# Moving the attention q and gate transposes from TensorE to VectorE block transposes with a DRAM round trip, with chunk order, buffer offsets and waits rearranged

A Trainium2 kernel in raw Bass, reviewed for correctness before it was run.

## The reference

~~~python
import jax, jax.numpy as jnp
from jax import lax
import numpy as np
D_MODEL = 2048
BATCH = 1
SEQ = 256
DEPTH = 1
CHUNK = 64
EPS = 1e-6
POOL_WIDTH = 1024
POOL_WINDOWS = (2, 4, 8, 16)
N_POOL_GROUPS = 4
POOL_GROUP = POOL_WIDTH // N_POOL_GROUPS
N_Q_HEADS = 16
N_KV_HEADS = 4
HEAD_DIM = 64
ATTN_WIDTH = N_Q_HEADS * HEAD_DIM
KV_WIDTH = N_KV_HEADS * HEAD_DIM
WINDOW = 128
WINDOW_CHUNKS = WINDOW // CHUNK
CONV_WIDTH = 1024
CONV_KERNEL = 31
N_BRANCHES = 3
IN_SPLITS = (POOL_WIDTH, POOL_WIDTH, ATTN_WIDTH, KV_WIDTH, KV_WIDTH, ATTN_WIDTH,
             CONV_WIDTH, CONV_WIDTH, CONV_WIDTH, N_BRANCHES * D_MODEL)
IN_WIDTH = 2 * POOL_WIDTH + 2 * ATTN_WIDTH + 2 * KV_WIDTH + 3 * CONV_WIDTH + N_BRANCHES * D_MODEL
kernel_name = "hybrid_pool_swa_conformer_parallel"
def rms_norm(x, g):
    xf = x.astype(jnp.float32)
    y = xf * lax.rsqrt(jnp.mean(xf * xf, axis=-1, keepdims=True) + EPS)
    return y.astype(x.dtype) * g
def layer_norm(x, g, b):
    xf = x.astype(jnp.float32)
    mu = jnp.mean(xf, axis=-1, keepdims=True)
    var = jnp.mean(jnp.square(xf - mu), axis=-1, keepdims=True)
    return ((xf - mu) * lax.rsqrt(var + EPS)).astype(x.dtype) * g + b
def multiscale_pool(u, pool_w, pool_scale):
    B, S, _ = u.shape
    ug = u.astype(jnp.float32).reshape(B, S, N_POOL_GROUPS, POOL_GROUP)
    cs = jnp.cumsum(ug, axis=1)
    t = jnp.arange(S)
    means = []
    for gi, w in enumerate(POOL_WINDOWS):
        c_g = cs[:, :, gi]
        prev = jnp.pad(c_g, ((0, 0), (w, 0), (0, 0)))[:, :S]
        cnt = jnp.minimum(t + 1, w).astype(jnp.float32)[None, :, None]
        means.append((c_g - prev) / cnt)
    mixed = (jnp.stack(means, axis=2) - ug).astype(u.dtype)
    y = jnp.einsum('bsgc,gcd->bsgd', mixed, pool_w)
    return y.reshape(B, S, POOL_WIDTH) * pool_scale
def window_attention(q, k, v, sink):
    B, S = q.shape[:2]
    nc = S // CHUNK
    grp = N_Q_HEADS // N_KV_HEADS
    qc = q.reshape(B, nc, CHUNK, N_KV_HEADS, grp, HEAD_DIM)
    pad = WINDOW_CHUNKS * CHUNK
    def band(t):
        tp = jnp.pad(t, ((0, 0), (pad, 0), (0, 0), (0, 0)))
        tp = tp.reshape(B, nc + WINDOW_CHUNKS, CHUNK, N_KV_HEADS, HEAD_DIM)
        return jnp.concatenate([tp[:, i:i + nc] for i in range(WINDOW_CHUNKS + 1)], axis=2)
    kb, vb = band(k), band(v)
    s = jnp.einsum('bnqhgd,bnkhd->bnhgqk', qc, kb).astype(jnp.float32) * (HEAD_DIM ** -0.5)
    n_keys = (WINDOW_CHUNKS + 1) * CHUNK
    key_chunk = jnp.arange(nc)[:, None] - WINDOW_CHUNKS + jnp.arange(n_keys)[None, :] // CHUNK
    valid = (key_chunk >= 0)[None, :, None, None, None, :]
    s = jnp.where(valid, s, -jnp.inf)
    sk = sink.astype(jnp.float32).reshape(1, 1, N_KV_HEADS, grp, 1, 1)
    m = jnp.maximum(jnp.max(s, axis=-1, keepdims=True), sk)
    p = jnp.exp(s - m)
    denom = jnp.sum(p, axis=-1, keepdims=True) + jnp.exp(sk - m)
    p = (p / denom).astype(v.dtype)
    o = jnp.einsum('bnhgqk,bnkhd->bnqhgd', p, vb)
    return o.reshape(B, S, ATTN_WIDTH)
def conformer_conv(a, b, dw, dw_b, ln_g, ln_b, pw):
    g = a * jax.nn.sigmoid(b)
    gp = jnp.pad(g, ((0, 0), (CONV_KERNEL - 1, 0), (0, 0)))
    y = lax.conv_general_dilated(gp, dw[:, None, :], window_strides=(1,), padding='VALID',
                                 dimension_numbers=('NWC', 'WIO', 'NWC'),
                                 feature_group_count=CONV_WIDTH) + dw_b
    y = jax.nn.silu(layer_norm(y, ln_g, ln_b))
    return y @ pw
def setup_inputs(seed: int = 0) -> dict:
    key = jax.random.key(seed)
    ks = jax.random.split(key, 20)
    f32 = jnp.float32
    def nrm(k, shape, scale):
        return jax.random.normal(k, shape, f32) * scale
    L, D = DEPTH, D_MODEL
    return {
        "x": nrm(ks[0], (BATCH, SEQ, D), 1.0),
        "c": nrm(ks[1], (BATCH, D), 1.0),
        "norm_g": 1.0 + nrm(ks[2], (L, D), 0.05),
        "w_ada": nrm(ks[3], (L, D, 3 * D), 0.5 * D ** -0.5),
        "b_ada": nrm(ks[4], (L, 3 * D), 0.01),
        "w_in": nrm(ks[5], (L, D, IN_WIDTH), D ** -0.5),
        "pool_w": nrm(ks[6], (L, N_POOL_GROUPS, POOL_GROUP, POOL_GROUP), POOL_GROUP ** -0.5),
        "pool_scale": 1.0 + nrm(ks[7], (L, POOL_WIDTH), 0.1),
        "attn_sink": nrm(ks[8], (L, N_Q_HEADS), 1.0),
        "conv_dw": nrm(ks[9], (L, CONV_KERNEL, CONV_WIDTH), CONV_KERNEL ** -0.5),
        "conv_dw_b": nrm(ks[10], (L, CONV_WIDTH), 0.01),
        "conv_ln_g": 1.0 + nrm(ks[11], (L, CONV_WIDTH), 0.05),
        "conv_ln_b": nrm(ks[12], (L, CONV_WIDTH), 0.01),
        "conv_pw": nrm(ks[13], (L, CONV_WIDTH, CONV_WIDTH), CONV_WIDTH ** -0.5),
        "w_branch_pool": nrm(ks[14], (L, POOL_WIDTH, D), POOL_WIDTH ** -0.5),
        "w_branch_attn": nrm(ks[15], (L, ATTN_WIDTH, D), ATTN_WIDTH ** -0.5),
        "w_branch_conv": nrm(ks[16], (L, CONV_WIDTH, D), CONV_WIDTH ** -0.5),
        "w_out": nrm(ks[17], (L, D, D), D ** -0.5),
        "final_g": 1.0 + nrm(ks[18], (D,), 0.05),
    }
def reference(x, c, norm_g, w_ada, b_ada, w_in, pool_w, pool_scale, attn_sink, conv_dw, conv_dw_b,
              conv_ln_g, conv_ln_b, conv_pw, w_branch_pool, w_branch_attn, w_branch_conv, w_out,
              final_g):
    B, S, _ = x.shape
    split_idx = np.cumsum(IN_SPLITS)[:-1].tolist()
    c_act = jax.nn.silu(c)
    for l in range(DEPTH):
        mod = c_act @ w_ada[l] + b_ada[l]
        shift, scale, gate = jnp.split(mod, 3, axis=-1)
        h = rms_norm(x, norm_g[l]) * (1 + scale[:, None]) + shift[:, None]
        proj = h @ w_in[l]
        pool_u, pool_z, q, k, v, attn_z, conv_a, conv_b, conv_z, gates = jnp.split(proj, split_idx, axis=-1)
        y_pool = multiscale_pool(pool_u, pool_w[l], pool_scale[l]) * jax.nn.silu(pool_z)
        y_attn = window_attention(q.reshape(B, S, N_Q_HEADS, HEAD_DIM),
                                  k.reshape(B, S, N_KV_HEADS, HEAD_DIM),
                                  v.reshape(B, S, N_KV_HEADS, HEAD_DIM),
                                  attn_sink[l]) * jax.nn.silu(attn_z)
        y_conv = conformer_conv(conv_a, conv_b, conv_dw[l], conv_dw_b[l], conv_ln_g[l], conv_ln_b[l],
                                conv_pw[l]) * jax.nn.silu(conv_z)
        g_pool, g_attn, g_conv = jnp.split(jax.nn.sigmoid(gates), 3, axis=-1)
        merged = (g_pool * (y_pool @ w_branch_pool[l])
                  + g_attn * (y_attn @ w_branch_attn[l])
                  + g_conv * (y_conv @ w_branch_conv[l]))
        x = x + gate[:, None] * (merged @ w_out[l])
    return rms_norm(x, final_g)
_drawn_inputs = setup_inputs
def setup_inputs(seed=0):
    import zlib
    import numpy as np
    out = dict(_drawn_inputs(seed))
    spreads = {}
    factors = {'norm_g': 6.072,
     'b_ada': 8.0,
     'pool_scale': 5.814,
     'attn_sink': 8.0,
     'conv_dw_b': 64.0,
     'conv_ln_g': 49.522,
     'conv_ln_b': 200.0}
    for name, (base, spread) in spreads.items():
        noise = np.random.default_rng([zlib.crc32(name.encode()), seed]).standard_normal(out[name].shape)
        drawn = base * np.exp(spread * noise) if base else spread * noise
        out[name] = __import__('jax').numpy.asarray(drawn.astype(out[name].dtype))
    for name, factor in factors.items():
        out[name] = (out[name] * factor).astype(out[name].dtype)
    return out
~~~

## The kernel before

This version passed the check below.

Parts that the change does not touch are left out, as marked.

~~~python
import concourse.bass as bass
from concourse import mybir
from contextlib import ExitStack
P = 128
D_MODEL, SEQ = 2048, 256
TH = SEQ // P
KT = D_MODEL // P
COLS = 512
PK = 4
RING = 4
EPS = 1e-6
BRANCH = 1024
BT = BRANCH // P
TAPS = 31
HEADS, KV_HEADS, HEAD_DIM = 16, 4, 64
GROUP = HEADS // KV_HEADS
CHUNK = 64
WINDOWS = (2, 4, 8, 16)
PAD = 16
SLOT = TAPS - 1 + SEQ
COL_POOL_U, COL_POOL_Z, COL_Q, COL_KV, COL_ATTN_Z = 0, 1024, 2048, 3072, 3584
COL_CONV_A, COL_CONV_B, COL_CONV_Z, COL_GATES = 4608, 5632, 6656, 7680
MASKED = -1e30
V_NORM_G, V_B_ADA, V_POOL_SCALE, V_DW_B, V_LN_G, V_LN_B, V_ROWS = 0, 16, 48, 56, 64, 72, 80
CHUNKS = [("a0", 4), ("b0", 4), ("a1", 4), ("b1", 4), ("u0", 4), ("u1", 4), ("zp0", 4), ("zp1", 4),
          ("gp0", 4), ("gp1", 4), ("bp0", 2), ("bp1", 2), ("gp2", 4), ("gp3", 4), ("bp2", 2), ("bp3", 2),
          ("za0", 4), ("kv", 4), ("q0", 4), ("q1", 4), ("za1", 4), ("ga0", 4), ("ga1", 4), ("zc0", 4), ("zc1", 4),
          ("ba0", 2), ("ba1", 2), ("ga2", 4), ("ga3", 4), ("ba2", 2), ("ba3", 2), ("pw0", 2), ("pw1", 2),
          ("gc0", 4), ("gc1", 4), ("bc0", 2), ("bc1", 2), ("gc2", 4), ("gc3", 4), ("bc2", 2), ("bc3", 2),
          ("o0", 4), ("o1", 4), ("o2", 4), ("o3", 4)]
OPEN = ("a0", "b0", "a1", "b1", "u0", "u1", "zp0")
QUARTERS = 4
WIDTH = len(OPEN)
OPENING = WIDTH * QUARTERS
STAY = 2
NUM, CHUNK_OF, END = {}, {}, {}
# ... lines 37 to 46 left out
M_END = _m
LOADS = [(_kind, 0, _i) for _kind in ("scale", "shift") for _i in range(4)]
# ... lines 49 to 53 left out
GATE_AFTER = (112, 113, 115, 116, 118, 119, 121, 122, 124, 125, 127, 128, 130, 131, 133, 134)
# ... lines 55 to 58 left out
LOAD_OF = {load: g for g, load in enumerate(LOADS)}
RAWS = 6
SLOT_OF, BEFORE = [], []
# ... lines 62 to 71 left out
def landed(g):
    return sum((32 if by_heads(load) else 16) for s, load in zip(SLOT_OF[:g + 1], LOADS) if s == SLOT_OF[g])
def shifts(g):
    return sum(load[0] == "shift" for load in LOADS[:g + 1])
def raws(g):
    return g + 1 - shifts(g)
HALVED = (1, WIDTH - 2, WIDTH - 1, WIDTH)
TAPS_AT = {m: 4 for m in range(27, 89)}
QUAD = 32
TURNS = ("glu0", "u0", "u1", "glu1")
def program(nc, a, out):
    F32 = mybir.dt.float32
    F32R = mybir.dt.float32r
    ALU = mybir.AluOpType
    ACT = mybir.ActivationFunctionType
    AX = mybir.AxisListType.X
    SHARE = 1280
    base = 16512
    KB = 1024
    def at(name, shape, dt, offset):
        return nc.alloc_sbuf_tensor_at(name, shape, dt, offset=base + offset)
    act_h = at("act_h", [P, KT, SEQ], F32R, 0)
# ... lines 94 to 124 left out
    k_chan = at("k_chan", [P, KV_HEADS // 2, SEQ], F32, 140 * KB)
    q_chan = at("q_chan", [P, 2, GROUP, SEQ], F32, 144 * KB)
    probs = at("probs", [P, GROUP * SEQ], F32, 152 * KB)
    probs_t = at("probs_t", [P, 2, COLS], F32, 156 * KB)
    zs_attn = at("zs_attn", [P, BT, SEQ], F32, 176 * KB)
    z_tok = at("z_tok", [P, TH, COLS], F32, 192 * KB)
    q_tok = at("q_tok", [P, TH, COLS], F32, 188 * KB)
    kv_tok = at("kv_tok", [P, TH, COLS], F32, 196 * KB)
    blocks = {name: at(f"blocks_{name}", [P, 4, 4, TH, QUAD], F32, offset * KB)
              for name, offset in (("glu0", 176), ("u0", 180), ("u1", 184), ("glu1", 188))}
    scratch = {name: nc.dram_tensor(f"turned_{name}", (QUAD, 4, 4 * TH, 4, QUAD), F32, kind="Internal").ap()
               for name in TURNS}
    y_h = at("y_h", [P, BT, SEQ], F32R, 144 * KB)
    y_l = at("y_l", [P, BT, SEQ], F32R, 152 * KB)
    merged = at("merged", [P, TH, D_MODEL], F32, 160 * KB)
    gate_sig = [at("gate_sig0", [P, TH, COLS], F32, 184 * KB), at("gate_sig1", [P, TH, COLS], F32, 188 * KB)]
    zs_conv = [at("zs_conv0", [P, TH, COLS], F32, 192 * KB), at("zs_conv1", [P, TH, COLS], F32, 196 * KB)]
    x_res = at("x_res", [P, TH, D_MODEL], F32, 128 * KB)
    final_rows = at("final_rows", [P, D_MODEL], F32, 176 * KB)
# ... lines 144 to 176 left out
    with ctx:
        def bank(name, shape):
            return ctx.enter_context(nc.psum_tensor(name, shape, F32))
        def sem(name):
            return ctx.enter_context(nc.semaphore(name))
# ... lines 182 to 204 left out
        part_copied, part_added, part_done = sem("part_copied"), sem("part_added"), sem("part_done")
        part_silu = sem("part_silu")
        var_ready, root_ready = sem("var_ready"), sem("root_ready")
        x_squared, x_scaled = sem("x_squared"), sem("x_scaled")
        x_t, x_copied = sem("x_transposed"), sem("x_copied")
        shift_copied = sem("shift_copied")
        mod_t, mod_ready = sem("mod_transposed"), sem("mod_ready")
        h_full, h_high, h_ready = sem("h_full"), sem("h_high"), sem("h_ready")
        glu_ready = sem("glu_ready")
        blocks_ready, blocks_stored = sem("blocks_ready"), sem("blocks_stored")
        turned = {name: sem(f"turned_{name}") for name in TURNS}
        conv_dve, ln_partial = sem("conv_dve"), sem("ln_partial")
        ln_summed, ln_centered, ln_squared = sem("ln_summed"), sem("ln_centered"), sem("ln_squared")
        ln_sq_summed, ln_scaled, ln_silu = sem("ln_sq_summed"), sem("ln_scaled"), sem("ln_silu")
        ln_high, ln_ready = sem("ln_high"), sem("ln_ready")
        pw_gated = sem("pw_gated")
        mixed_ready = sem("mixed_ready")
        pool_mm, pool_z_used = sem("pool_mm"), sem("pool_z_used")
        k_t, k_copied, q_t, q_copied = sem("k_transposed"), sem("k_copied"), sem("q_transposed"), sem("q_copied")
        scores_done, scores_read, max_ready = sem("scores_done"), sem("scores_read"), sem("max_ready")
        exp_done, probs_ready = sem("exp_done"), sem("probs_ready")
        z_t, z_copied = sem("z_transposed"), sem("z_copied")
        probs_td, probs_copied = sem("probs_transposed"), sem("probs_copied")
        pv_done, attn_ready = sem("pv_done"), sem("attn_ready")
        y_t, y_high, y_ready = sem("y_transposed"), sem("y_high"), sem("y_ready")
        merged_ready = sem("merged_ready")
        gate_summed, gate_rows_mm, gate_added = sem("gate_summed"), sem("gate_rows_mm"), sem("gate_added")
        sums_high, sums_low, weights_gated = sem("gate_sums_high"), sem("gate_sums_low"), sem("weights_gated")
        res_ready, res_squared = sem("res_ready"), sem("res_squared")
        tile_summed, rstd_ready = sem("tile_summed"), sem("rstd_ready")
        out_ready, out_high = sem("out_ready"), sem("out_high_half_ready")
        block = ctx.enter_context(nc.Block())
        w_in = a["w_in"][0].rearrange("(k p) n -> p k n", p=P)
        w_ada = a["w_ada"][0].rearrange("(p k) n -> p k n", k=KT)
        w_pw = a["conv_pw"][0].rearrange("(k p) n -> p k n", p=P)
        w_out = a["w_out"][0].rearrange("(k p) n -> p k n", p=P)
# ... lines 241 to 245 left out
        SOURCE = {"a0": (w_in, COL_CONV_A), "a1": (w_in, COL_CONV_A + COLS), "b0": (w_in, COL_CONV_B),
# ... lines 247 to 254 left out
        for j in range(4):
# ... lines 256 to 258 left out
            SOURCE[f"o{j}"] = (w_out, COLS * j)
        def freed(name):
            return acc_free[NUM[name] % 2], NUM[name] // 2 + 1
        def sums_of(name):
            return acc[NUM[name] % 2] if name in NUM else pa_tok
        PARTS = WIDTH - STAY
# ... lines 265 to 271 left out
        UNITS = 2 * KV_HEADS
        PAIRS = GROUP // 2
        def unit_pair(u):
            return u // 4
        def unit_heads(u):
# ... lines 277 to 320 left out
        def _(pool):
            count = [0]
            def chained(ins):
                count[0] += 1
                ins.then_inc(pool_chain, 1)
                pool.wait_ge(pool_chain, count[0])
            chained(nc.gpsimd.memset(ident[:, :], 0.0))
            nc.gpsimd.affine_select(out=ident[:, :], in_=ident[:, :], compare_op=ALU.not_equal, fill=1.0,
                                    base=0, pattern=[[-1, P]], channel_multiplier=1).then_inc(ident_ready, 1)
            for row, name, rows in ((V_NORM_G, "norm_g", 16), (V_B_ADA, "b_ada", 32),
                                    (V_POOL_SCALE, "pool_scale", 8), (V_DW_B, "conv_dw_b", 8),
                                    (V_LN_G, "conv_ln_g", 8), (V_LN_B, "conv_ln_b", 8)):
                pool.dma_start(vec_rows[row:row + rows, :], a[name][0, 0:P * rows].rearrange("(r p) -> r p", p=P)
                               ).then_inc(vec_loaded, 16)
            pool.dma_start(tap_rows[0:TAPS, :], a["conv_dw"][0]).then_inc(tap_loaded, 16)
            nc.gpsimd.iota(inv_count[:, 3, :], pattern=[[1, PAD]], base=1, channel_multiplier=0,
                           allow_small_or_imprecise_dtypes=True).then_inc(counts_ready, 1)
# ... lines 338 to 341 left out
            nc.gpsimd.memset(mask[CHUNK:P, P:P + CHUNK], MASKED).then_inc(consts_ready, 1)
            pool.wait_ge(h_ready, KT)
            pool.dma_start(sinks, a["attn_sink"][0, :].partition_broadcast(P)).then_inc(sink_loaded, 16)
            pool.dma_start(pool_w[:, :, :, :], a["pool_w"][0].rearrange("g (k p) n -> p g k n", p=P)
                           ).then_inc(pool_w_loaded, 16)
            nc.gpsimd.memset(conv_slots[:, 2:BT + 2, 0:TAPS - 1], 0.0)
            nc.gpsimd.memset(pool_in[:, :, 0:PAD], 0.0).then_inc(pads_ready, 1)
            def store_blocks(name):
                pool.wait_ge(blocks_ready, TURNS.index(name) + 1)
                for a_ in range(4):
                    pool.dma_start(scratch[name].rearrange("j b n a i -> j (b n) a i")[:, :, a_, :],
                                   blocks[name][QUAD * a_:QUAD * (a_ + 1), :, :, :, :].rearrange("j b t h i -> j (b t h) i")
                                   ).then_inc(blocks_stored, 16)
                pool.wait_ge(blocks_stored, 16 * 4 * (TURNS.index(name) + 1))
            def load_turned(name, dst):
                for t in range(4):
                    pool.dma_start(dst[:, t, :], scratch[name].rearrange("j b (t h) a i -> t b j (h a i)", t=4)[t]
                                   ).then_inc(turned[name], 16)
            store_blocks("glu0")
            load_turned("glu0", conv_slots[:, 2:6, TAPS - 1:SLOT])
            store_blocks("u0")
            load_turned("u0", pool_in[:, 0:4, PAD:PAD + SEQ])
            store_blocks("u1")
            load_turned("u1", pool_in[:, 4:8, PAD:PAD + SEQ])
            store_blocks("glu1")
            load_turned("glu1", conv_slots[:, 6:10, TAPS - 1:SLOT])
            pool.wait_ge(used, END["pw1"])
            pool.dma_start(x_res[:, :, :], x_rows).then_inc(x_res_loaded, 16)
            pool.dma_start(final_rows[:, :], a["final_g"].partition_broadcast(P)).then_inc(final_loaded, 16)
            pool.wait_ge(y_t, 4)
            pool.dma_start(gate_rows[:, :], a["b_ada"][0, 2 * D_MODEL:3 * D_MODEL].partition_broadcast(P)
                           ).then_inc(gate_b_loaded, 16)
        @block.scalar
        def _(act):
            def split(m):
                if m < M_END:
# ... lines 378 to 382 left out
                    if m >= RING:
                        act.wait_ge(used, m - RING + 1)
                    if m >= M_END - RING:
                        act.wait_ge(weights_gated, m - M_END + RING + 1)
                    low, rest = slice(0, PK // 2), slice(PK // 2, PK)
                    if m in HALVED:
# ... lines 389 to 393 left out
                        return
                    nc.scalar.activation(wh[:, m % RING], raw[SLOT_OF[g]][:, :, :], ACT.Copy).then_inc(high_done, 1)
            def evacuate(name, dst, func):
                act.wait_ge(used, END[name])
                nc.scalar.activation(dst, sums_of(name)[:, :, :], func).then_inc(acc_free[NUM[name] % 2], 1)
            def spread(dst, src, ready, count, signal):
                act.wait_ge(ready, count)
                nc.scalar.activation(dst, src, ACT.Copy).then_inc(signal, 1)
            def by_tiles(bank_):
                return bank_[:, :].rearrange("p (t s) -> p t s", t=4)
            act.wait_ge(c_loaded, 16)
# ... lines 405 to 417 left out
            def first_split_tile(t):
                act.wait_ge(first_loaded, 16)
                nc.scalar.activation(wh[:, 0, t, :], raw[SLOT_OF[load_of(0)]][:, t, :], ACT.Copy).then_inc(first_high, 1)
            def first_split_rest():
                g = load_of(0)
                tiles = slice(PK // 2, PK)
                act.wait_ge(loaded[SLOT_OF[g]], landed(g))
                nc.scalar.activation(wh[:, 0, tiles, :], raw[SLOT_OF[g]][:, tiles, :], ACT.Copy).then_inc(high_done, 1)
            def modulate_tile(t):
                act.wait_ge(first_products, 1)
# ... lines 428 to 491 left out
            def copy_probs(u):
                width = COLS * (u % 2 + 1)
                act.wait_ge(probs_td, u + 1)
                nc.scalar.activation(probs_t[:, :, :].rearrange("p k c -> p (k c)")[:, 0:width],
                                     pb[:, 0:width], ACT.Copy).then_inc(probs_copied, 1)
            def take_heads(name, dst, func):
                act.wait_ge(used, END[name])
                for h in range(TH):
                    last = nc.scalar.activation(
# ... lines 501 to 508 left out
            def gate_sigmoid(name, buffer, merges):
                if merges:
                    act.wait_ge(merged_ready, merges)
                evacuate(name, gate_sig[buffer][:, :, :], ACT.Sigmoid)
            def square_result(j, h, ready):
# ... lines 514 to 519 left out
            for m in range(OPENING - WIDTH - RING + 1, M_END):
                if m == 22:
                    evacuate("b0", glu_b[:, :, :], ACT.Sigmoid)
                if m == 25:
                    act.wait_ge(part_done, 2)
                    nc.scalar.activation(part["b1"][:, :, :], part["b1"][:, :, :], ACT.Sigmoid).then_inc(part_silu, 1)
                if m == 28:
                    act.wait_ge(part_done, 5)
                    nc.scalar.activation(pool_silu[0][:, :, :], part["zp0"][:, :, :], ACT.Silu).then_inc(part_silu, 1)
                if m == 31:
                    act.wait_ge(turned["glu1"], 64)
                    evacuate("zp1", pool_silu[1][:, :, :], ACT.Silu)
                if m in (36, 38):
                    b = (m - 36) // 2
                    act.wait_ge(y_t, 1 + b)
                    for t in range(4):
                        k = 4 * b + t
                        last = nc.scalar.activation(y_h[:, k, :], (pb, pa)[b][:, bass.ts(t, SEQ)], ACT.Copy,
                                                    scale=vec[:, V_POOL_SCALE + k:V_POOL_SCALE + k + 1])
                    last.then_inc(y_high, 1)
                if m == 59:
                    take_heads("za0", z_tok, ACT.Silu)
                if m == 61:
                    spread(zs_attn[:, 0:4, :], by_tiles(pa), z_t, 1, z_copied)
                if m == 63:
                    evacuate("kv", kv_tok[:, :, :], ACT.Copy)
                if m == 65:
                    spread(k_chan[:, :, :], pb[:, 0:COLS].rearrange("p (t s) -> p t s", t=2), k_t, 1, k_copied)
                if m == 67:
                    act.wait_ge(merged_ready, 4)
                    take_heads("q0", q_tok, ACT.Copy)
                if m == 69:
                    spread(q_chan[:, 0, :, :], by_tiles(pa), q_t, 1, q_copied)
                if m == 71:
                    take_heads("q1", q_tok, ACT.Copy)
                if m == 72:
                    spread(q_chan[:, 1, :, :], by_tiles(pa), q_t, 2, q_copied)
                if m == 75:
                    take_heads("za1", z_tok, ACT.Silu)
                for u in range(UNITS):
                    if m == score_step(u) + 2:
                        copy_probs(u)
                    if m == score_step(u) + 1:
                        softmax_exp(u)
                if m == 76:
                    spread(zs_attn[:, 4:8, :], by_tiles(pa), z_t, 2, z_copied)
                if m == 87:
                    evacuate("zc0", zs_conv[0][:, :, :], ACT.Silu)
                    attention_high(0)
                if m == 90:
                    attention_high(1)
                if m == 91:
                    act.wait_ge(pv_done, UNITS)
                    evacuate("zc1", zs_conv[1][:, :, :], ACT.Silu)
                if m in (35, 39, 47, 51):
                    j = (35, 39, 47, 51).index(m)
                    gate_sigmoid(f"gp{j}", j % 2, max(j - 1, 0))
                if m in (79, 83, 99, 103):
                    j = (79, 83, 99, 103).index(m)
                    gate_sigmoid(f"ga{j}", j % 2, 3 + j)
                if m in (115, 119, 127, 131):
                    j = (115, 119, 127, 131).index(m)
                    gate_sigmoid(f"gc{j}", j % 2, 7 + j)
                if m == 95:
                    act.wait_ge(ln_centered, 1)
                    nc.scalar.activation(squares[:, :, :], conv_acc, ACT.Square).then_inc(ln_squared, 1)
                if m == 98:
                    act.wait_ge(var_ready, 2)
                    nc.scalar.activation(ln_rstd[:, :], ln_stat[:, :], ACT.Sqrt).then_inc(root_ready, 1)
# ... lines 589 to 595 left out
                if m == 100:
                    act.wait_ge(ln_silu, 1)
                    nc.scalar.activation(c_h[:, :, :], conv_acc, ACT.Copy).then_inc(ln_high, 1)
                if m in (111, 113):
                    b = (m - 111) // 2
                    spread(y_h[:, 4 * b:4 * b + 4, :], by_tiles((pa, pb)[b]), y_t, 3 + b, y_high)
                if m in (113, 119, 125, 131):
# ... lines 603 to 606 left out
                    else:
                        nc.scalar.activation(ones_high[:, :], ones[:, :], ACT.Copy)
                    nc.scalar.activation(gate_high[:, :], gate_sums[:, :], ACT.Copy).then_inc(sums_high, 1)
                if m in (131, 133, 135, 137):
                    j = (m - 131) // 2
# ... lines 612 to 618 left out
            for h in range(TH):
# ... lines 620 to 623 left out
                some = x_res[:, h, SHARE:D_MODEL]
                nc.scalar.activation(some, some, ACT.Copy, scale=out_rstd[:, h:h + 1]).then_inc(out_high, 1)
                act.wait_ge(out_high, h + 1)
                act.dma_start(out_rows[:, h, SHARE:D_MODEL], some).then_inc(stored, 16)
        @block.vector
        def _(dve):
# ... lines 630 to 634 left out
            def split(m):
                if m in HALVED:
                    low, rest = slice(0, PK // 2), slice(PK // 2, PK)
                    dve.wait_ge(half_high, HALVED.index(m) + 1)
                    nc.vector.tensor_tensor(wl[:, m % RING, low, :], raw[SLOT_OF[load_of(m)]][:, low, :],
                                            wh[:, m % RING, low, :].bitcast(F32), ALU.subtract).then_inc(half_low, 1)
# ... lines 641 to 822 left out
            def conv_tap(i):
# ... lines 824 to 828 left out
                if pair == 2 and rest == 0:
                    dve.wait_ge(turned["glu1"], 64)
                window, tap = conv_slots[:, t + 2, k:k + SEQ], taps[:, TAPS * t + k:TAPS * t + k + 1]
                sums = conv_slots[:, t, 0:SEQ]
# ... lines 833 to 841 left out
            def pool_windows(i):
                dve.wait_ge(pads_ready, 1)
                dve.wait_ge(turned[f"u{i}"], 64)
                for g in (2 * i, 2 * i + 1):
                    u = pool_in[:, 2 * g:2 * g + 2, :]
# ... lines 847 to 864 left out
            def pool_gated(i):
                half = zs_pool[:, :, bass.ts(i, COLS)]
                dve.wait_ge(pool_mm, i + 1)
                if i:
                    dve.wait_ge(*freed("zp1"))
                else:
                    dve.wait_ge(part_silu, 2)
                nc.vector.tensor_tensor(half, (pb_tok, pa_tok)[i], pool_silu[i][:, :, :], ALU.mult
                                        ).then_inc(pool_z_used, 1)
            def score_max(u):
# ... lines 875 to 888 left out
                nc.vector.scalar_tensor_tensor(masked, scores, HEAD_DIM ** -0.5,
                                               shown.unsqueeze(1).broadcast_to([P, GROUP, width]),
                                               ALU.mult, ALU.add).then_inc(scores_read, 1)
                dve.wait_ge(scores_read, u + 1)
                chained(nc.vector.tensor_reduce(row_max, masked, AX, ALU.max))
                chained(nc.vector.tensor_tensor(highest, highest, sink, ALU.max))
# ... lines 895 to 898 left out
                dve.wait_ge(exp_done, u + 1)
                chained(nc.vector.tensor_tensor(denom, denom, sink_exp, ALU.add))
                chained(nc.vector.reciprocal(inv_den, denom))
                heads = probs[:, 0:GROUP * width].rearrange("p (g k) -> p g k", g=GROUP)
                nc.vector.tensor_tensor(heads, heads, inv_den.unsqueeze(2).broadcast_to([P, GROUP, width]), ALU.mult
                                        ).then_inc(probs_ready, 1)
            def attend(u):
                h, tile = u % 2, 4 * unit_pair(u) + PAIRS * (u // 2 % 2)
                dve.wait_ge(pv_done, u + 1)
                dve.wait_ge(z_copied, unit_pair(u) + 1)
                z = zs_attn[:, tile:tile + PAIRS, P * h:P * (h + 1)]
                nc.vector.tensor_tensor(z, pb[:, 0:PAIRS * P].rearrange("p (n q) -> p n q", n=PAIRS), z, ALU.mult
                                        ).then_inc(attn_ready, 1)
            def attention_low(p):
                tiles = slice(4 * p, 4 * p + 4)
                dve.wait_ge(y_high, 3 + p)
                dve.wait_ge(probs_td, UNITS)
                nc.vector.tensor_tensor(y_l[:, tiles, :], zs_attn[:, tiles, :], y_h[:, tiles, :].bitcast(F32), ALU.subtract
                                        ).then_inc(y_ready, 1)
            def merge(branch, j):
                name = "b" + branch + str(j)
                total = merged[:, :, bass.ts(j, COLS)]
                gates = gate_sig[j % 2][:, :, :]
                dve.wait_ge(*freed("g" + branch + str(j)))
                dve.wait_ge(used, END[name])
                if branch == "p":
                    nc.vector.tensor_tensor(total, sums_of(name)[:, :, :], gates, ALU.mult
                                            ).then_inc(acc_free[NUM[name] % 2], 1)
                    dve.wait_ge(*freed(name))
                    nc.vector.engine_nop().then_inc(merged_ready, 1)
                else:
                    nc.vector.tensor_tensor(gates, sums_of(name)[:, :, :], gates, ALU.mult
                                            ).then_inc(acc_free[NUM[name] % 2], 1)
                    dve.wait_ge(*freed(name))
                    nc.vector.tensor_tensor(total, total, gates, ALU.add).then_inc(merged_ready, 1)
            def gate_piece(q, i):
                g = LOAD_OF["gate", q, i]
# ... lines 936 to 938 left out
                for t in range(PK):
# ... lines 940 to 942 left out
                    else:
# ... lines 944 to 947 left out
                        last = nc.vector.scalar_tensor_tensor(gate_sums[:, :], src, column, gate_sums[:, :],
                                                              ALU.mult, ALU.add)
                    last.then_inc(gate_summed if t < PK - 1 else raw_done, 1)
            def residual(j):
                name, cols = f"o{j}", bass.ts(j, COLS)
                dve.wait_ge(used, END[name])
                if j:
                    dve.wait_ge(res_ready, j)
                nc.vector.tensor_tensor(out_tmp[:, :, :], sums_of(name)[:, :, :],
                                        gate_rows[:, cols].unsqueeze(1).broadcast_to([P, TH, COLS]), ALU.mult
                                        ).then_inc(acc_free[NUM[name] % 2], 1)
                dve.wait_ge(*freed(name))
                nc.vector.tensor_tensor(x_res[:, :, cols], x_res[:, :, cols], out_tmp[:, :, :], ALU.add
                                        ).then_inc(res_ready, 1)
# ... lines 962 to 969 left out
            for m in range(OPENING - WIDTH - RING + 1, M_END):
                if m == 20:
                    add_part(m)
                if m == 22:
                    dve.wait_ge(*freed("b0"))
                    nc.vector.tensor_tensor(glu_a[0][:, :, :], sums_of("a0")[:, :, :], glu_b[:, :, :], ALU.mult
                                            ).then_inc(acc_free[NUM["a0"] % 2], 1)
                    dve.wait_ge(*freed("a0"))
                    turn_blocks("glu0", glu_a[0][:, :, :])
                if m in (23, 24, 25, 26, 27):
# ... lines 980 to 993 left out
                if m in (37, 39):
                    b = (m - 37) // 2
                    dve.wait_ge(y_high, 1 + b)
                    for t in range(4):
                        k = 4 * b + t
                        last = nc.vector.scalar_tensor_tensor(y_l[:, k, :], (pb, pa)[b][:, bass.ts(t, SEQ)],
                                                              vec[:, V_POOL_SCALE + k:V_POOL_SCALE + k + 1],
                                                              y_h[:, k, :].bitcast(F32), ALU.mult, ALU.subtract)
                    last.then_inc(y_ready, 1)
                if m in (88, 91):
                    attention_low((m - 88) // 3)
                for u in range(UNITS):
                    if m == score_step(u) + 1:
                        normalize(u)
                for branch, first in (("p", 42), ("a", 94), ("c", 122)):
                    for j in range(4):
                        if m == first + 12 * (j // 2) + 2 * (j % 2):
                            merge(branch, j)
                if m == 92:
                    dve.wait_ge(conv_dve, BT * TAPS)
                    nc.vector.tensor_reduce(ln_stat[:, :], conv_acc.rearrange("p t s -> p s t"), AX, ALU.add
                                            ).then_inc(ln_partial, 1)
# ... lines 1016 to 1036 left out
                if m in (110, 112):
                    j = (m - 110) // 2
                    name = f"pw{j}"
                    dve.wait_ge(*freed(f"zc{j}"))
                    dve.wait_ge(used, END[name])
                    dve.wait_ge(ln_ready, 1)
                    nc.vector.tensor_tensor(zs_conv[j][:, :, :], sums_of(name)[:, :, :], zs_conv[j][:, :, :], ALU.mult
# ... lines 1044 to 1099 left out
        def _(pe):
# ... lines 1101 to 1171 left out
            def halves(m):
                for h in range(TH):
# ... lines 1174 to 1178 left out
                    for i in range(PK):
                        if h == 0:
                            split_ready(m, i)
                        ins = products(act_h, act_l, PK * (m // WIDTH) + i, m % RING, i, part_banks[turn % 3], h,
                                       i == 0, i == PK - 1)
                ins.then_inc(used, 1)
            def x_transposes(b):
                if b >= 2:
# ... lines 1187 to 1238 left out
            def pool_mix(i):
                pe.wait_ge(mixed_ready, i + 1)
                pe.wait_ge(pool_w_loaded, 16)
                pe.wait_ge(turned[f"u{i}"], 64)
                dst = (pb, pa)[i]
                for h in range(TH):
# ... lines 1245 to 1248 left out
                            ins = nc.tensor.matmul(dst[:, COLS * h + SEQ * gg:COLS * h + SEQ * (gg + 1)],
                                                   pool_in[:, 2 * g + k, lo:lo + P], pool_w[:, g, k, :],
                                                   start=(k == 0), stop=(k == 1))
                ins.then_inc(pool_mm, 1)
            def unit_scores(u):
                h = u % 2
                width = P * (h + 1)
                if u:
                    pe.wait_ge(scores_read, u)
                if u == 3:
                    pe.wait_ge(z_copied, 2)
                pe.wait_ge(q_copied, 1 + min(u, 1))
                pe.wait_ge(k_copied, 1)
                for n, j, hkv, g in sorted(unit_heads(u), key=lambda head: (head[3], head[1])):
                    rows = slice(HEAD_DIM * j, HEAD_DIM * (j + 1))
                    ins = nc.tensor.matmul(pa[:, SEQ * n:SEQ * n + width], q_chan[rows, unit_pair(u), g, P * h:P * (h + 1)],
                                           k_chan[rows, unit_pair(u), 0:width], start=True, stop=True)
                ins.then_inc(scores_done, 1)
            def unit_transpose(u):
                h = u % 2
                width = P * (h + 1)
# ... lines 1270 to 1277 left out
            def unit_values(u):
# ... lines 1279 to 1287 left out
                ins.then_inc(pv_done, 1)
            def column_sums(dst, ready):
                nc.tensor.matmul(dst, ones[:, :], ln_stat[:, :], start=True, stop=True).then_inc(ready, 1)
            for m in range(OPENING - WIDTH, M_END - RING):
                name, i, pieces = CHUNK_OF[m]
# ... lines 1293 to 1300 left out
                if name in ("bp0", "ba0", "bc0"):
                    lhs = (y_h, y_l)
                    pe.wait_ge(y_ready, {"bp0": 1, "ba0": 3, "bc0": 5}[name] + i)
                elif name[0] == "b" and name[1] in "pac":
                    lhs = (y_h, y_l)
# ... lines 1306 to 1308 left out
                elif name == "o0":
                    pe.wait_ge(y_ready, 7 + i)
                piece(*lhs, PK * i, m, sums_of(name), first, i == pieces - 1)
                if m in (33, 35):
                    pool_mix((m - 33) // 2)
                if m == 36:
                    pe.wait_ge(pool_z_used, 1)
                    transpose4(pb, block_of(zs_pool, 0), y_t)
                if m == 38:
                    pe.wait_ge(pool_z_used, 2)
                    transpose4(pa, block_of(zs_pool, COLS), y_t)
                if m in (61, 76):
                    b = (m - 61) // 15
                    pe.wait_ge(*freed(f"za{b}"))
                    if b:
                        pe.wait_ge(scores_read, 3)
                    else:
                        pe.wait_ge(y_ready, 2)
                    transpose4(pa, block_of(z_tok), z_t)
                if m == 65:
                    pe.wait_ge(*freed("kv"))
                    pe.wait_ge(y_ready, 1)
                    for t in range(2):
                        for h in range(TH):
                            ins = nc.tensor.transpose(pb[:, SEQ * t + P * h:SEQ * t + P * (h + 1)],
                                                      kv_tok[:, h, P * t:P * (t + 1)], ident[:, :])
                    ins.then_inc(k_t, 1)
                if m == 69:
                    pe.wait_ge(*freed("q0"))
                    pe.wait_ge(z_copied, 1)
                    transpose4(pa, block_of(q_tok), q_t)
                if m == 72:
                    pe.wait_ge(*freed("q1"))
                    pe.wait_ge(scores_read, 1)
                    transpose4(pa, block_of(q_tok), q_t)
                for u in range(UNITS):
                    if m == score_step(u) + 2:
                        unit_transpose(u)
                    if m == score_step(u) + 3:
                        unit_values(u)
                for u in range(UNITS):
                    if m == score_step(u):
                        unit_scores(u)
                if m == 93:
                    pe.wait_ge(ln_partial, 1)
                    pe.wait_ge(scores_read, UNITS)
                    column_sums(pa[:, 0:SEQ], ln_summed)
                if m == 97:
                    pe.wait_ge(ln_partial, 2)
                    column_sums(pa[:, COLS:COLS + SEQ], ln_sq_summed)
                if m in (111, 113):
                    b = (m - 111) // 2
                    pe.wait_ge(*freed(f"pw{b}"))
                    if b:
                        pe.wait_ge(y_ready, 4)
                    else:
                        pe.wait_ge(var_ready, 2)
                    transpose4((pa, pb)[b], block_of(zs_conv[b]), y_t)
                if m in (114, 120, 126, 132):
# ... lines 1368 to 1371 left out
                    else:
                        pe.wait_ge(y_ready, 5)
                    nc.tensor.matmul(pa[:, 0:COLS], ones_high[:, :], gate_high[:, :], start=True, stop=False)
                    nc.tensor.matmul(pa[:, 0:COLS], ones_high[:, :], gate_low[:, :], start=False, stop=True
                                     ).then_inc(gate_rows_mm, 1)
                if m in (131, 133, 135, 137):
                    j = (m - 131) // 2
                    pe.wait_ge(merged_ready, 9 + j)
                    if j == 2:
                        pe.wait_ge(gate_added, 4)
                    else:
                        pe.wait_ge(y_ready, (6, 7, 0, 8)[j])
                    transpose4((pb, pb, pa, pb)[j], block_of(merged, COLS * j), y_t)
            pe.wait_ge(*freed("o1"))
            for h in range(TH):
                for r in range(RING):
# ... lines 1388 to 1394 left out
_INPUTS = ["x", "c", "norm_g", "w_ada", "b_ada", "w_in", "pool_w", "pool_scale", "attn_sink", "conv_dw",
           "conv_dw_b", "conv_ln_g", "conv_ln_b", "conv_pw", "w_branch_pool", "w_branch_attn",
           "w_branch_conv", "w_out", "final_g"]
def kernel(**inputs):
# ... lines 1399 to 1403 left out
    for name in _INPUTS:
        array = np.ascontiguousarray(inputs[name])
        arrays[f"in_{name}"] = array
        args[name] = nc.dram_tensor(f"in_{name}", array.shape, mybir.dt.from_np(array.dtype),
                                    kind="ExternalInput").ap()
    out = nc.dram_tensor("out", (1, SEQ, D_MODEL), mybir.dt.float32, kind="ExternalOutput").ap()
# ... lines 1410 to 1413 left out
~~~

## The change

The q and attn_z tiles no longer go through PE transposes and ScalarE copies. VectorE transposes them in 32x32 blocks, and the GpSimd queue stores the blocks to DRAM scratch and reloads them channel-major into `q_chan` and `zs_attn`. `q0` is projected before `kv` so that the round trip overlaps the kv projection. The `glu1` blocks move to 196 KB, so that the `zp1` evacuation need not wait for their round trip.

~~~diff
--- before.py
+++ after.py
@@ -23,9 +23,9 @@
 MASKED = -1e30
 V_NORM_G, V_B_ADA, V_POOL_SCALE, V_DW_B, V_LN_G, V_LN_B, V_ROWS = 0, 16, 48, 56, 64, 72, 80
 CHUNKS = [("a0", 4), ("b0", 4), ("a1", 4), ("b1", 4), ("u0", 4), ("u1", 4), ("zp0", 4), ("zp1", 4),
           ("gp0", 4), ("gp1", 4), ("bp0", 2), ("bp1", 2), ("gp2", 4), ("gp3", 4), ("bp2", 2), ("bp3", 2),
-          ("za0", 4), ("kv", 4), ("q0", 4), ("q1", 4), ("za1", 4), ("ga0", 4), ("ga1", 4), ("zc0", 4), ("zc1", 4),
+          ("za0", 4), ("q0", 4), ("kv", 4), ("q1", 4), ("za1", 4), ("ga0", 4), ("ga1", 4), ("zc0", 4), ("zc1", 4),
           ("ba0", 2), ("ba1", 2), ("ga2", 4), ("ga3", 4), ("ba2", 2), ("ba3", 2), ("pw0", 2), ("pw1", 2),
           ("gc0", 4), ("gc1", 4), ("bc0", 2), ("bc1", 2), ("gc2", 4), ("gc3", 4), ("bc2", 2), ("bc3", 2),
           ("o0", 4), ("o1", 4), ("o2", 4), ("o3", 4)]
 OPEN = ("a0", "b0", "a1", "b1", "u0", "u1", "zp0")
@@ -77,9 +77,9 @@
     return g + 1 - shifts(g)
 HALVED = (1, WIDTH - 2, WIDTH - 1, WIDTH)
 TAPS_AT = {m: 4 for m in range(27, 89)}
 QUAD = 32
-TURNS = ("glu0", "u0", "u1", "glu1")
+TURNS = ("glu0", "u0", "u1", "glu1", "z0", "q0", "q1", "z1")
 def program(nc, a, out):
     F32 = mybir.dt.float32
     F32R = mybir.dt.float32r
     ALU = mybir.AluOpType
@@ -130,9 +130,9 @@
     z_tok = at("z_tok", [P, TH, COLS], F32, 192 * KB)
     q_tok = at("q_tok", [P, TH, COLS], F32, 188 * KB)
     kv_tok = at("kv_tok", [P, TH, COLS], F32, 196 * KB)
     blocks = {name: at(f"blocks_{name}", [P, 4, 4, TH, QUAD], F32, offset * KB)
-              for name, offset in (("glu0", 176), ("u0", 180), ("u1", 184), ("glu1", 188))}
+              for name, offset in (("glu0", 176), ("u0", 180), ("u1", 184), ("glu1", 196), ("z0", 184), ("q0", 184), ("q1", 184), ("z1", 188))}
     scratch = {name: nc.dram_tensor(f"turned_{name}", (QUAD, 4, 4 * TH, 4, QUAD), F32, kind="Internal").ap()
                for name in TURNS}
     y_h = at("y_h", [P, BT, SEQ], F32R, 144 * KB)
     y_l = at("y_l", [P, BT, SEQ], F32R, 152 * KB)
@@ -210,25 +210,24 @@
         shift_copied = sem("shift_copied")
         mod_t, mod_ready = sem("mod_transposed"), sem("mod_ready")
         h_full, h_high, h_ready = sem("h_full"), sem("h_high"), sem("h_ready")
         glu_ready = sem("glu_ready")
-        blocks_ready, blocks_stored = sem("blocks_ready"), sem("blocks_stored")
-        turned = {name: sem(f"turned_{name}") for name in TURNS}
         conv_dve, ln_partial = sem("conv_dve"), sem("ln_partial")
         ln_summed, ln_centered, ln_squared = sem("ln_summed"), sem("ln_centered"), sem("ln_squared")
         ln_sq_summed, ln_scaled, ln_silu = sem("ln_sq_summed"), sem("ln_scaled"), sem("ln_silu")
         ln_high, ln_ready = sem("ln_high"), sem("ln_ready")
         pw_gated = sem("pw_gated")
         mixed_ready = sem("mixed_ready")
         pool_mm, pool_z_used = sem("pool_mm"), sem("pool_z_used")
-        k_t, k_copied, q_t, q_copied = sem("k_transposed"), sem("k_copied"), sem("q_transposed"), sem("q_copied")
+        k_t, k_copied = sem("k_transposed"), sem("k_copied")
         scores_done, scores_read, max_ready = sem("scores_done"), sem("scores_read"), sem("max_ready")
         exp_done, probs_ready = sem("exp_done"), sem("probs_ready")
-        z_t, z_copied = sem("z_transposed"), sem("z_copied")
         probs_td, probs_copied = sem("probs_transposed"), sem("probs_copied")
         pv_done, attn_ready = sem("pv_done"), sem("attn_ready")
         y_t, y_high, y_ready = sem("y_transposed"), sem("y_high"), sem("y_ready")
         merged_ready = sem("merged_ready")
+        blocks_ready, blocks_stored = sem("blocks_ready"), sem("blocks_stored")
+        turned = {name: sem(f"turned_{name}") for name in TURNS}
         gate_summed, gate_rows_mm, gate_added = sem("gate_summed"), sem("gate_rows_mm"), sem("gate_added")
         sums_high, sums_low, weights_gated = sem("gate_sums_high"), sem("gate_sums_low"), sem("weights_gated")
         res_ready, res_squared = sem("res_ready"), sem("res_squared")
         tile_summed, rstd_ready = sem("tile_summed"), sem("rstd_ready")
@@ -353,19 +352,32 @@
                                    blocks[name][QUAD * a_:QUAD * (a_ + 1), :, :, :, :].rearrange("j b t h i -> j (b t h) i")
                                    ).then_inc(blocks_stored, 16)
                 pool.wait_ge(blocks_stored, 16 * 4 * (TURNS.index(name) + 1))
             def load_turned(name, dst):
+                pool.dma_start(dst.rearrange("p t s -> p (t s)"), scratch[name].rearrange("j b n a i -> b j (n a i)")
+                               ).then_inc(turned[name], 16)
+            def load_rows(name, dst):
                 for t in range(4):
                     pool.dma_start(dst[:, t, :], scratch[name].rearrange("j b (t h) a i -> t b j (h a i)", t=4)[t]
                                    ).then_inc(turned[name], 16)
             store_blocks("glu0")
-            load_turned("glu0", conv_slots[:, 2:6, TAPS - 1:SLOT])
+            load_rows("glu0", conv_slots[:, 2:6, TAPS - 1:SLOT])
             store_blocks("u0")
-            load_turned("u0", pool_in[:, 0:4, PAD:PAD + SEQ])
+            load_rows("u0", pool_in[:, 0:4, PAD:PAD + SEQ])
             store_blocks("u1")
-            load_turned("u1", pool_in[:, 4:8, PAD:PAD + SEQ])
+            load_rows("u1", pool_in[:, 4:8, PAD:PAD + SEQ])
             store_blocks("glu1")
-            load_turned("glu1", conv_slots[:, 6:10, TAPS - 1:SLOT])
+            load_rows("glu1", conv_slots[:, 6:10, TAPS - 1:SLOT])
+            store_blocks("z0")
+            pool.wait_ge(y_t, 2)
+            load_turned("z0", zs_attn[:, 0:4, :])
+            store_blocks("q0")
+            pool.wait_ge(used, END["bp3"])
+            load_turned("q0", q_chan[:, 0, :, :])
+            store_blocks("q1")
+            load_turned("q1", q_chan[:, 1, :, :])
+            store_blocks("z1")
+            load_turned("z1", zs_attn[:, 4:8, :])
             pool.wait_ge(used, END["pw1"])
             pool.dma_start(x_res[:, :, :], x_rows).then_inc(x_res_loaded, 16)
             pool.dma_start(final_rows[:, :], a["final_g"].partition_broadcast(P)).then_inc(final_loaded, 16)
             pool.wait_ge(y_t, 4)
@@ -526,9 +538,8 @@
                 if m == 28:
                     act.wait_ge(part_done, 5)
                     nc.scalar.activation(pool_silu[0][:, :, :], part["zp0"][:, :, :], ACT.Silu).then_inc(part_silu, 1)
                 if m == 31:
-                    act.wait_ge(turned["glu1"], 64)
                     evacuate("zp1", pool_silu[1][:, :, :], ACT.Silu)
                 if m in (36, 38):
                     b = (m - 36) // 2
                     act.wait_ge(y_t, 1 + b)
@@ -538,32 +549,26 @@
                                                     scale=vec[:, V_POOL_SCALE + k:V_POOL_SCALE + k + 1])
                     last.then_inc(y_high, 1)
                 if m == 59:
                     take_heads("za0", z_tok, ACT.Silu)
-                if m == 61:
-                    spread(zs_attn[:, 0:4, :], by_tiles(pa), z_t, 1, z_copied)
                 if m == 63:
-                    evacuate("kv", kv_tok[:, :, :], ACT.Copy)
-                if m == 65:
-                    spread(k_chan[:, :, :], pb[:, 0:COLS].rearrange("p (t s) -> p t s", t=2), k_t, 1, k_copied)
-                if m == 67:
                     act.wait_ge(merged_ready, 4)
                     take_heads("q0", q_tok, ACT.Copy)
+                if m == 67:
+                    evacuate("kv", kv_tok[:, :, :], ACT.Copy)
                 if m == 69:
-                    spread(q_chan[:, 0, :, :], by_tiles(pa), q_t, 1, q_copied)
+                    spread(k_chan[:, :, :], pb[:, 0:COLS].rearrange("p (t s) -> p t s", t=2), k_t, 1, k_copied)
                 if m == 71:
+                    act.wait_ge(blocks_ready, TURNS.index("q0") + 1)
                     take_heads("q1", q_tok, ACT.Copy)
-                if m == 72:
-                    spread(q_chan[:, 1, :, :], by_tiles(pa), q_t, 2, q_copied)
                 if m == 75:
+                    act.wait_ge(blocks_ready, TURNS.index("z0") + 1)
                     take_heads("za1", z_tok, ACT.Silu)
                 for u in range(UNITS):
                     if m == score_step(u) + 2:
                         copy_probs(u)
                     if m == score_step(u) + 1:
                         softmax_exp(u)
-                if m == 76:
-                    spread(zs_attn[:, 4:8, :], by_tiles(pa), z_t, 2, z_copied)
                 if m == 87:
                     evacuate("zc0", zs_conv[0][:, :, :], ACT.Silu)
                     attention_high(0)
                 if m == 90:
@@ -575,8 +580,10 @@
                     j = (35, 39, 47, 51).index(m)
                     gate_sigmoid(f"gp{j}", j % 2, max(j - 1, 0))
                 if m in (79, 83, 99, 103):
                     j = (79, 83, 99, 103).index(m)
+                    if j < 2:
+                        act.wait_ge(turned[("q1", "z1")[j]], 16)
                     gate_sigmoid(f"ga{j}", j % 2, 3 + j)
                 if m in (115, 119, 127, 131):
                     j = (115, 119, 127, 131).index(m)
                     gate_sigmoid(f"gc{j}", j % 2, 7 + j)
@@ -904,9 +911,9 @@
                                         ).then_inc(probs_ready, 1)
             def attend(u):
                 h, tile = u % 2, 4 * unit_pair(u) + PAIRS * (u // 2 % 2)
                 dve.wait_ge(pv_done, u + 1)
-                dve.wait_ge(z_copied, unit_pair(u) + 1)
+                dve.wait_ge(turned[f"z{unit_pair(u)}"], 16)
                 z = zs_attn[:, tile:tile + PAIRS, P * h:P * (h + 1)]
                 nc.vector.tensor_tensor(z, pb[:, 0:PAIRS * P].rearrange("p (n q) -> p n q", n=PAIRS), z, ALU.mult
                                         ).then_inc(attn_ready, 1)
             def attention_low(p):
@@ -999,8 +1006,23 @@
                         last = nc.vector.scalar_tensor_tensor(y_l[:, k, :], (pb, pa)[b][:, bass.ts(t, SEQ)],
                                                               vec[:, V_POOL_SCALE + k:V_POOL_SCALE + k + 1],
                                                               y_h[:, k, :].bitcast(F32), ALU.mult, ALU.subtract)
                     last.then_inc(y_ready, 1)
+                if m == 61:
+                    dve.wait_ge(*freed("za0"))
+                    dve.wait_ge(merged_ready, 4)
+                    turn_blocks("z0", z_tok[:, :, :])
+                if m == 65:
+                    dve.wait_ge(*freed("q0"))
+                    dve.wait_ge(turned["z0"], 16)
+                    turn_blocks("q0", q_tok[:, :, :])
+                if m == 73:
+                    dve.wait_ge(*freed("q1"))
+                    dve.wait_ge(turned["q0"], 16)
+                    turn_blocks("q1", q_tok[:, :, :])
+                if m == 77:
+                    dve.wait_ge(*freed("za1"))
+                    turn_blocks("z1", z_tok[:, :, :])
                 if m in (88, 91):
                     attention_low((m - 88) // 3)
                 for u in range(UNITS):
                     if m == score_step(u) + 1:
@@ -1254,11 +1276,11 @@
                 h = u % 2
                 width = P * (h + 1)
                 if u:
                     pe.wait_ge(scores_read, u)
-                if u == 3:
-                    pe.wait_ge(z_copied, 2)
-                pe.wait_ge(q_copied, 1 + min(u, 1))
+                else:
+                    pe.wait_ge(y_ready, 2)
+                pe.wait_ge(turned[f"q{unit_pair(u)}"], 16)
                 pe.wait_ge(k_copied, 1)
                 for n, j, hkv, g in sorted(unit_heads(u), key=lambda head: (head[3], head[1])):
                     rows = slice(HEAD_DIM * j, HEAD_DIM * (j + 1))
                     ins = nc.tensor.matmul(pa[:, SEQ * n:SEQ * n + width], q_chan[rows, unit_pair(u), g, P * h:P * (h + 1)],
@@ -1316,32 +1338,16 @@
                     transpose4(pb, block_of(zs_pool, 0), y_t)
                 if m == 38:
                     pe.wait_ge(pool_z_used, 2)
                     transpose4(pa, block_of(zs_pool, COLS), y_t)
-                if m in (61, 76):
-                    b = (m - 61) // 15
-                    pe.wait_ge(*freed(f"za{b}"))
-                    if b:
-                        pe.wait_ge(scores_read, 3)
-                    else:
-                        pe.wait_ge(y_ready, 2)
-                    transpose4(pa, block_of(z_tok), z_t)
-                if m == 65:
+                if m == 69:
                     pe.wait_ge(*freed("kv"))
                     pe.wait_ge(y_ready, 1)
                     for t in range(2):
                         for h in range(TH):
                             ins = nc.tensor.transpose(pb[:, SEQ * t + P * h:SEQ * t + P * (h + 1)],
                                                       kv_tok[:, h, P * t:P * (t + 1)], ident[:, :])
                     ins.then_inc(k_t, 1)
-                if m == 69:
-                    pe.wait_ge(*freed("q0"))
-                    pe.wait_ge(z_copied, 1)
-                    transpose4(pa, block_of(q_tok), q_t)
-                if m == 72:
-                    pe.wait_ge(*freed("q1"))
-                    pe.wait_ge(scores_read, 1)
-                    transpose4(pa, block_of(q_tok), q_t)
                 for u in range(UNITS):
                     if m == score_step(u) + 2:
                         unit_transpose(u)
                     if m == score_step(u) + 3:
~~~

## The check

The check is the build for the chip, then a run in the instruction-level simulator with its race detector on. The run must end, and the outputs must be finite and agree with the reference within bounds. The ways it can end:

A. it passes
B. a data race: two accesses to the same memory (SBUF, PSUM or DRAM) that nothing orders, a PSUM bank conflict among them
C. a semaphore race: a wait that different increments can meet, or an increment or clear that is not ordered with a wait and can change what the wait sees
D. deadlock or hang: instructions wait on each other for ever, whether the build finds the cycle, the simulator stops, or the run times out
E. NaN or inf turns up in an output or on the way
F. wrong values: finite, but they differ from the reference by more than the check allows
G. a read of memory that was never written or still holds another tile's data, or an access out of bounds
H. the build refuses the kernel: no space, an operand or instruction that the hardware rules do not allow, or a check of the builder such as low-precision accumulation
I. the chip stops the program with an error

## The review, before the run

**Layout.** The store writes `scratch[j,b,n,a,i] = blocks[32a+j,b,t,h,i]` with n = (t h). The new load reads `b j (n a i)` into `p (t s)`. This gives dst[32b+j, t, 128h+32a+i], exactly what the four-DMA `load_rows` produces. `q_chan[:, 0]` and `zs_attn[:, 0:4]` are contiguous per partition, so the merge is legal. A 2-D destination against a 3-D source is already the accepted form. Dtypes are F32 throughout.

**Counts.**
- `load_rows` gives 64, and conv, pool windows and pool mix wait for 64.
- `load_turned` gives 16, and every q/z wait is for 16.
- `blocks_stored` is waited in full after every four stores.
- Four semaphores are removed and four added.

**Steps.** The swap makes za0 56–59, q0 60–63, kv 64–67, q1 68–71 and za1 72–75. `freed`, `END` and `acc` follow by name. Evacuations at 59, 63, 67, 71 and 75 match the last steps.

**Deadlock.** DVE 61 → pool z0 → DVE 65 → pool q0 → unit 0 on PE. DVE 73 needs ACT 71, which needs PE step 71 and `blocks_ready` 6. DVE 77 needs ACT 75. No backward edge was found.

**Reuse in the attention phase.**
- 184 KB: z0 waits `merged_ready` 4, q0 waits `turned["z0"]`, q1 waits `turned["q0"]`, and ga0 waits `turned["q1"]`.
- 188 KB: `q_tok` waits `merged_ready` 4. The second write waits for the q0 turn. z1 blocks follow the q1 read on the same engine, with VectorE self-waits such as `scores_read` expected in between. ga1 waits `turned["z1"]`.
- 192 KB: za1 waits for the z0 turn. zc0 at 87 follows the `turned["z1"]` wait at 83.
- `q_chan` over `y_h`: the pool waits `used` for bp3.
- `pa`: unit 0 waits `y_ready` 2. `pb`: `k_copied` covers the k transposes.
- `kv_tok` over the new glu1 blocks at 196 KB: conv pair 2 starts at m = 27 + 124/4 = 58 and waits `turned["glu1"]`. PE step 67 needs a later VectorE split, so the `used` wait for kv covers it.

**Opening phase: least trusted.** The old ACT wait at m == 31, `act.wait_ge(turned["glu1"], 64)`, is deleted because glu1 leaves 188 KB. That wait did more. The pool stores u1 before glu1 and waits for the store, so the ACT wait also proved that the u1 store had finished reading `blocks["u1"]` at 184 KB.

`gate_sig0` lies at the same 184 KB. ACT writes it at m == 35 through `gate_sigmoid("gp0", 0, 0)`. With `merges` 0, its only visible wait is `used` ≥ 36.

`used` 36 proves PE piece 35. That piece precedes `pool_mix(1)` in the same PE iteration, and `pool_mix(1)` is where PE waits for `turned["u1"]`. `pool_mix(0)` at 33 proves only u0.

The other route is VectorE's `pool_windows(1)`, which waits `turned["u1"]`. The loop start at 18 and PE's start at 21 suggest that split(35) runs in VectorE iteration 31. The route orders the write only if `pool_windows(1)` runs before that split. The call is not shown. `pool_mix` sits at 33 and 35, and the schedule usually places a producer one or two steps ahead, so 33 or 34 looks likely. In that case the DMA read of the u1 blocks and the ACT write of `gate_sig0` have no ordering edge, although in time they are far apart.

The new 196 KB offset for glu1 is a second, smaller doubt. The visible buffers there (`kv_tok`, `zs_conv1`) are later. The locations of `part`, `pool_silu`, the GLU buffers and any pool temporaries are not shown.

**Numerics and initialisation.** Block transposes only move data, and each block and destination is fully written before use.

A 0.41, B 0.46, C 0.02, D 0.04, E 0.01, F 0.03, G 0.01, H 0.02, I 0.00

Forecast: B

## The result

The version failed with a data race.

~~~text
RaceCondition: Single-core race (core 0)
WRITE(gate_sig0_106) without proper synchronization with prior op READ(blocks_u1_97) that updates blocks_stored to 144, but this WRITE only waited on blocks_stored >= 128. The prior op is SDMA packets on SWDGE queue 0 (qPoolDynamic) engines 0,1,2,3,4,5,6,7,8,9,10,11,12,13,14,15 (#25 on engine 0).
Prior Instruction I-592 :  PL DMACopy wait:S[blocks_ready]>=3 out=[dt.float32@turned_u1_set:[[128, 1024], [1, 1], [1, 32]]] in=[dt.float32@blocks_u1_97_set:[[1024, 32], [32, 32], [1, 32]]] queue=qPoolDynamic mode=Copy oob_is_err=True cce_op=AluOpType.bypass single_packet=False ant_dge_precooked=False  update:S[blocks_stored]+=16
Current Instruction I-856 : ACT Activation wait:S[used]>=36 out=[dt.float32@gate_sig0_106_set:[[1024, 128], [1, 1024]]] in=[dt.float32@acc_odd_set:[[1024, 128], [1, 1024]], 0, 1, 0] func=ActivationFunctionType.Sigmoid  update:S[acc_odd_free]++1
~~~

## The repair

A later version passed the same check. Against the failing version:

~~~diff
--- before.py
+++ after.py
@@ -572,18 +572,20 @@
                     evacuate("zc0", zs_conv[0][:, :, :], ACT.Silu)
                     attention_high(0)
                 if m == 90:
                     attention_high(1)
                 if m == 91:
                     act.wait_ge(pv_done, UNITS)
                     evacuate("zc1", zs_conv[1][:, :, :], ACT.Silu)
                 if m in (35, 39, 47, 51):
                     j = (35, 39, 47, 51).index(m)
+                    if j == 0:
+                        act.wait_ge(turned["u1"], 64)
                     gate_sigmoid(f"gp{j}", j % 2, max(j - 1, 0))
                 if m in (79, 83, 99, 103):
                     j = (79, 83, 99, 103).index(m)
                     if j < 2:
                         act.wait_ge(turned[("q1", "z1")[j]], 16)
                     gate_sigmoid(f"ga{j}", j % 2, 3 + j)
                 if m in (115, 119, 127, 131):
                     j = (115, 119, 127, 131).index(m)
                     gate_sigmoid(f"gc{j}", j % 2, 7 + j)
~~~

## Why

**The overlap.** `blocks["u1"]` and `gate_sig0` both begin at 184 KB. Each takes 4 KB per partition: 4·4·2·32 and 2·512 floats. VectorE fills the blocks, and four GpSimd-queue DMAs read them into DRAM scratch. ACT later writes gate sigmoids over the same bytes. That write must come after all four reads have landed.

**What ordered it before.** At `m == 31` ACT executed `act.wait_ge(turned["glu1"], 64)`. The pool queue stores u1, waits for the store, loads u1, stores glu1, waits again, and only then loads glu1. A wait on glu1's load therefore also proved the u1 store complete. The change moved glu1 from 188 KB to 196 KB and deleted that wait. Glu1 no longer shares 188 KB with `gate_sig1`, but u1 stayed at 184 KB under `gate_sig0`.

**The arithmetic of the message.**
- Each store is four DMAs of +16. Glu0 brings `blocks_stored` to 64, u0 to 128 and u1 to 192. The read that takes it to 144 is the first u1 store. Its `blocks_ready>=3` matches `TURNS.index("u1") + 1`.
- Seven opening chunks of four pieces are steps 0–27, `zp1` is 28–31 and `gp0` is 32–35. So `END["gp0"]` is 36, and `wait:S[used]>=36` is the `gp0` evacuation at `m == 35`, with `merges` 0.
- PE step 33 ran `pool_mix(0)`, which waits `turned["u0"]`. The pool issued that load after `blocks_stored` reached 128. This is a visible route to the tool's "only waited on blocks_stored >= 128".
- In step 35 PE issues `piece(...)` first and `pool_mix(1)` after it. The 36th increment of `used` therefore does not include the `turned["u1"]` wait inside `pool_mix(1)`.

Another possible route is VectorE's `pool_windows(1)`, which also waits `turned["u1"]`. It would help if it preceded VectorE work on which PE piece 35, or an ACT wait ahead of the write, depends. Its call site is left out, but the tool found no such edge. The other three u1 stores (160, 176, 192) stand unordered by the same reasoning; the tool names only the first.

**The repair.** It adds two lines: `if j == 0:` and `act.wait_ge(turned["u1"], 64)`, ahead of the `gp0` sigmoid. The u1 loads are issued only after `pool.wait_ge(blocks_stored, 16 * 4 * (TURNS.index(name) + 1))`, which is 192 for u1. All four loads landing (64) therefore implies all four reads of the blocks are done. This is a real order from reader to overwriter, so it cures the fault. It also asks for less than the deleted wait, which made ACT stand for glu1 as well.

Every line of that diff serves this fault, and that version passed. The new offset for glu1, the single-DMA `load_turned`, the chunk swap, the q and z turns and the semaphore moves are all unchanged between the failing and the passing version, so none of them needed correction for this check.

**Not settled.** How far apart the two accesses were in time is not shown, nor is the place where `pool_windows(1)` is called.

## On a chip

It could do harm. The architecture overview of the Trainium skill says engines run in parallel and are ordered only by semaphores, so a late u1 store could read gate sigmoids in place of u values and feed wrong numbers to the pooling branch. Whether a chip's timing would ever bring the two together is not shown.

## The review in hindsight

The review forecast B and named the pair the tool reported: the u1 store reading `blocks["u1"]` against ACT's write of `gate_sig0` for `gp0`.

The deciding step was to ask what else the deleted wait had proved: "so the ACT wait also proved that the u1 store had finished reading `blocks["u1"]` at 184 KB." It then checked the remaining wait and saw that `used` 36 covers piece 35 but not `pool_mix(1)`, which follows that piece in the same PE iteration. Both steps follow from printed lines.

The remaining link, VectorE's `pool_windows(1)`, depends on a call left out. The review said so and used the spacing of `pool_mix` to judge that the call came too late for piece 35. The tool's 128 agrees with there being no edge that way. That open link fits the near-even 0.41 for A and 0.46 for B.

Its second doubt, glu1 at 196 KB, proved harmless: the passing version keeps that offset.

## What to carry to other kernels

Before deleting a semaphore wait because its buffer has moved, list everything the wait proved through the earlier waits of the issuing queue, not only the buffer it names. Where the issuing engine waited for a DMA transfer's full semaphore count before it issued a later one, a wait on the later one also orders the earlier (here the wait on glu1's load proved the u1 stores, which the queue had waited for). Each buffer those transfers read needs an order that still stands before it is overwritten. When a progress count such as `used` must supply that order, check whether the instruction that does the needed wait comes before or after the counted increment in the same iteration.
